# A change to a kernel

A Trainium2 kernel in raw Bass. Each change is traced through the code before it is run; then its result is given, and at the end why.

## The inputs

From the reference program:

~~~python
D_MODEL = 1024
BATCH = 1
SEQ = 256
DEPTH = 2
GRID_W = 64
A_HEADS = 4
A_DH = 64
B_HEADS = 8
B_DH = 64
NA_MAX_ROWS = 8
NA_COLS = 16
T5_BUCKETS = 32
T5_MAX_DIST = 128
Q_BLOCK = 128
C_HEADS = 4
C_DK = 128
C_DV = 256
C_GATE_RANK = 16
C_GATE_NORM = 16.0
C_CHUNK = 64
N_GROUPS = 4
EXP_PER_GROUP = 8
N_EXPERTS = N_GROUPS * EXP_PER_GROUP
TOP_K_IN_GROUP = 2
D_EXPERT = 512
EPS = 1e-6
MIX_WIDTH = A_HEADS * 2 * A_DH + B_HEADS * B_DH
EV_IN = 3 * A_HEADS * 2 * A_DH + 3 * B_HEADS * B_DH
OD_SIZES = (C_HEADS * C_DK, C_HEADS * C_DK, C_HEADS * C_DV, C_HEADS * C_DV, C_GATE_RANK, C_GATE_RANK)
OD_IN = sum(OD_SIZES)
N_EVEN = (DEPTH + 1) // 2
N_ODD = DEPTH // 2
kernel_name = "hybrid_diffattn_natten_gla_hmoe"
_drawn_inputs = setup_inputs
def setup_inputs(seed: int = 0) -> dict:
    key = jax.random.key(seed)
    ks = jax.random.split(key, 26)
    nrm = lambda k, shape, scale: jax.random.normal(k, shape, jnp.float32) * scale
    gain = lambda k, shape: 1.0 + nrm(k, shape, 0.02)
    return {
        'x': nrm(ks[0], (BATCH, SEQ, D_MODEL), 1.0),
        't5_bias': nrm(ks[1], (T5_BUCKETS, A_HEADS), 0.5),
        'norm_mix': gain(ks[2], (DEPTH, D_MODEL)),
        'norm_ffn': gain(ks[3], (DEPTH, D_MODEL)),
        'norm_final': gain(ks[4], (D_MODEL,)),
        'ev_w_in': nrm(ks[5], (N_EVEN, D_MODEL, EV_IN), D_MODEL ** -0.5),
        'ev_lambda': nrm(ks[6], (N_EVEN, 4, A_DH), 0.1),
        'ev_subln': gain(ks[7], (N_EVEN, 2 * A_DH)),
        'ev_rpb': nrm(ks[8], (N_EVEN, B_HEADS, 2 * NA_MAX_ROWS - 1, 2 * NA_COLS - 1), 0.5),
        'ev_w_out': nrm(ks[9], (N_EVEN, MIX_WIDTH, D_MODEL), MIX_WIDTH ** -0.5),
        'od_w_in': nrm(ks[10], (N_ODD, D_MODEL, OD_IN), D_MODEL ** -0.5),
        'od_w_gk_fwd': nrm(ks[11], (N_ODD, C_GATE_RANK, C_HEADS * C_DK), C_GATE_RANK ** -0.5),
        'od_b_gk_fwd': nrm(ks[12], (N_ODD, C_HEADS * C_DK), 0.1),
        'od_w_gk_bwd': nrm(ks[13], (N_ODD, C_GATE_RANK, C_HEADS * C_DK), C_GATE_RANK ** -0.5),
        'od_b_gk_bwd': nrm(ks[14], (N_ODD, C_HEADS * C_DK), 0.1),
        'od_out_norm': gain(ks[15], (N_ODD, C_DV)),
        'od_w_out': nrm(ks[16], (N_ODD, C_HEADS * C_DV, D_MODEL), (C_HEADS * C_DV) ** -0.5),
        'moe_w_grp': nrm(ks[17], (DEPTH, D_MODEL, N_GROUPS), D_MODEL ** -0.5),
        'moe_b_grp': nrm(ks[18], (DEPTH, N_GROUPS), 0.01),
        'moe_w_exp': nrm(ks[19], (DEPTH, D_MODEL, N_EXPERTS), D_MODEL ** -0.5),
        'moe_b_exp': nrm(ks[20], (DEPTH, N_EXPERTS), 0.01),
        'moe_w_gate': nrm(ks[21], (DEPTH, N_EXPERTS, D_MODEL, D_EXPERT), D_MODEL ** -0.5),
        'moe_w_up': nrm(ks[22], (DEPTH, N_EXPERTS, D_MODEL, D_EXPERT), D_MODEL ** -0.5),
        'moe_w_down': nrm(ks[23], (DEPTH, N_EXPERTS, D_EXPERT, D_MODEL), D_EXPERT ** -0.5),
    }
def setup_inputs(seed=0):
    import zlib
    import numpy as np
    out = dict(_drawn_inputs(seed))
    spreads = {}
    factors = {'norm_final': 2.869, 'od_b_gk_fwd': 2.71, 'od_out_norm': 3.193, 'moe_b_exp': 3.342}
    for name, (base, spread) in spreads.items():
        noise = np.random.default_rng([zlib.crc32(name.encode()), seed]).standard_normal(out[name].shape)
        drawn = base * np.exp(spread * noise) if base else spread * noise
        out[name] = __import__('jax').numpy.asarray(drawn.astype(out[name].dtype))
    for name, factor in factors.items():
        out[name] = (out[name] * factor).astype(out[name].dtype)
    return out
~~~

## The kernel

This version passes the check below. Parts that the changes do not touch are left out, as marked.

~~~python
from contextlib import ExitStack
import math
import concourse.bass as bass
import numpy as np
from concourse import mybir
OUTS = ["out"]
P = 128
F32 = mybir.dt.float32
I32 = mybir.dt.int32
ALU = mybir.AluOpType
ACT = mybir.ActivationFunctionType
AX_X = mybir.AxisListType.X
SEQ, D = 256, 1024
TILES = SEQ // P
KT = D // P
EPS = 1e-6
HALF = 512
# ... lines 18 to 21 left out
ROWS = SEQ // GRID_W
# ... lines 23 to 25 left out
C_HEADS, C_DK, C_DV, C_RANK, C_CHUNK = 4, 128, 256, 16, 64
C_GATE_NORM = 16.0
HUGE = 3.0e38
GROUPS, PER_GROUP, D_EXPERT = 4, 8, 512
EXPERTS = GROUPS * PER_GROUP
FAR = 1048576.0
FT = D_EXPERT // P
# ... lines 33 to 42 stand in the diff
EARLY_GROUPS = LIGHT_GROUPS - 1
HEAVY_ROUND = 2 * EARLY_GROUPS
ROUNDS = HEAVY_ROUND + 3
LAST = ROUNDS - 1
# ... lines 47 to 52 stand in the diff
SCRATCH = 1024
PARAMS = 5 * KT + 75
C_IDENT, C_TRIF, C_TRIB, C_RANKU, C_ONES, C_IOTA, C_CMASK, C_FALL, C_END = np.cumsum(
# ... lines 56 to 88 left out
    half, exact = T5_BUCKETS // 2, T5_BUCKETS // 4
# ... lines 90 to 94 left out
    at = P - 1 + np.arange(3 * P)[None, :] - np.arange(P)[:, None]
# ... lines 96 to 102 left out
        for rows, blocks in ((slice(0, EDGE_Q), (2 * t, 2 * t + 1)), (slice(EDGE_Q, P), (2, 1))):
# ... lines 104 to 111 left out
def parameters(a):
    def blocks(g):
# ... lines 114 to 119 left out
    return np.ascontiguousarray(np.concatenate(parts, axis=1))
# ... lines 121 to 126 left out
def out_units(w):
    return np.ascontiguousarray(w.reshape(KT, P, 2, HALF).transpose(2, 1, 0, 3).reshape(2, P, UNIT))
def low_rank_columns(w):
    out = np.zeros((P, KT, 32 + C_RANK), np.float32)
# ... lines 131 to 140 stand in the diff
                                ).reshape(layers, EXPERTS, P, UNIT)
def build(nc, A, out):
    ctx = ExitStack()
    with ctx:
        def sb(name, shape, dt=F32):
            return ctx.enter_context(nc.sbuf_tensor("sb_" + name, shape, dt))
        def sem(name):
            return ctx.enter_context(nc.semaphore(name))
        ctx.enter_context(nc.allow_non_contiguous_dma(reason="small strided constants"))
        x = sb("x", [P, TILES, D])
        hn = sb("hn", [P, TILES, D])
# ... lines 152 to 155 left out
        weights = sb("weights", [P, IN_UNITS * UNIT + ARENA])
        passes = sb("passes", [P, 2], I32)
        order = sb("order", [P, EXPERTS], I32)
# ... lines 159 to 168 stand in the diff
            assert used[0] <= ARENA, used[0]
            return arena[:, used[0] - n:used[0]]
        ident = cst[:, C_IDENT:C_IDENT + 128]
        tri = [cst[:, C_TRIF:C_TRIF + 128], cst[:, C_TRIB:C_TRIB + 128]]
        before = cst[:, C_RANKU:C_RANKU + 128]
# ... lines 174 to 198 left out
        wr = sb("wr", [P, 2, KT, 36])
        used[0] = 0
# ... lines 201 to 221 left out
        used[0] = 0
# ... lines 223 to 244 left out
        used[0] = 5 * UNIT
        hsel = hT
        sel = carve(TILES * GROUP_SLOTS).rearrange("p (t s) -> p t s", t=TILES)
        hid = carve(HALF)
        up_rows = arena[:, used[0]:used[0] + UNIT // 2]
# ... lines 250 to 263 left out
        squared = arena[:, used[0]:used[0] + HALF]
        rt_tmp = carve(2 * TILES * EXPERTS).rearrange("p (k e) -> p k e", e=EXPERTS)
        rt_new = carve(2 * TILES * EXPERTS).rearrange("p (k e) -> p k e", e=EXPERTS)
        rt_key = carve(EXPERTS)
        rt_heavy = carve(EXPERTS)
# ... lines 269 to 288 stand in the diff
        lead_loaded = sem("lead_loaded")
        cst_loaded = sem("cst_loaded")
# ... lines 291 to 295 left out
        gfin_psum, gfin_done = sem("gfin_psum"), sem("gfin_done")
# ... lines 297 to 310 left out
        x_done = sem("x_done")
        proj_psum = sem("proj_psum")
# ... lines 313 to 331 left out
        exp_route = sem("exp_route")
        mask_done = sem("mask_done")
# ... lines 334 to 344 stand in the diff
                self.early_sel = sem(name + "_early_sel")
                self.gselT_psum = sem(name + "_gselT_psum")
                self.gselT_done = sem(name + "_gselT_done")
                self.gath_psum = sem(name + "_gath_psum")
                self.hsel_done = sem(name + "_hsel_done")
                self.early_gath = sem(name + "_early_gath")
                self.early_hsel = sem(name + "_early_hsel")
                self.silu_done = sem(name + "_silu_done")
                self.hid_done = sem(name + "_hid_done")
                self.hidT_psum = sem(name + "_hidT_psum")
                self.hidT_done = sem(name + "_hidT_done")
                self.y0_psum = sem(name + "_y0_psum")
                self.y0_done = sem(name + "_y0_done")
# ... lines 358 to 365 stand in the diff
        GATHER_BANKS = (7, 5, 6, 7)
# ... lines 367 to 373 stand in the diff
        def halves_in(n):
            return OUT_ORDER + [(1, 1)] if n % 2 else TURN_ORDER[1]
# ... lines 376 to 405 left out
        def _(sp):
            rows_free = ((mixT_done, 2), (mixT_done, 6))
            arena_free = ((o_psum, 8 + B_PAIRS), (mixT_done, 2 + 4))
# ... lines 409 to 415 stand in the diff
                            sp.dma_start(unit[c][:, at:at + D], w_ins[layer][c][:, at:at + D]
                                         ).then_inc(first_full[b], 16)
                            at += D
                    sp.dma_start(unit[c][:, at:UNIT], w_ins[layer][c][:, at:UNIT]).then_inc(in_full[c], 16)
                    if layer == 0 and c == 2:
                        sp.dma_start(lamrow, A["ev_lambda"].rearrange("l a d -> l (a d)").partition_broadcast(P)
                                     ).then_inc(tables_loaded, 16)
                        sp.dma_start(spread.rearrange("p t n -> p (t n)"), A["token_spread"]).then_inc(tables_loaded, 16)
                        sp.dma_start(biasA.rearrange("p h c -> p (h c)"),
                                     A["distance_rows"].rearrange("p h c -> p (h c)")).then_inc(tables_loaded, 16)
                if layer == 0:
# ... lines 427 to 445 stand in the diff
                    sp.dma_start(wgk[at:at + C_RANK, :], A[w][0]).then_inc(gates_loaded, 16)
# ... lines 447 to 523 stand in the diff
                mixer_weights(layer)
# ... lines 525 to 530 left out
                with sp.If(extra > 0):
                    for kind in KINDS:
                        sp.wait_ge(main.used[kind], layer * ROUNDS + HEAVY_ROUND + 1)
# ... lines 534 to 537 left out
                    for kind in KINDS:
                        sp.wait_ge(more.used[kind], (past + extra) * ROUNDS + 1)
# ... lines 540 to 544 left out
            for t in range(TILES):
                for half in range(2):
                    cols = slice(half * HALF, (half + 1) * HALF)
                    sp.wait_ge(x_done, 2 * t + half + 1)
                    sp.dma_start(out[0, t * P:(t + 1) * P, cols], y[:, t, cols]).then_inc(out_stored, 16)
            sp.wait_ge(out_stored, 16 * TILES * 2)
        @block.gpsimd
        def _(gp):
            gp.memset(warm, 1.0).then_inc(gp_done, 1)
            gp.memset(dif[:, 0, 0:P], 0.0).then_inc(gp_done, 1)
            gp.wait_ge(lead_loaded, 16)
            gp.wait_ge(cst_loaded, 2 * 16)
# ... lines 557 to 559 left out
            gp.wait_ge(wr_scaled, 2)
            for t in range(TILES):
                rows = slice(64 * (1 - t), 64 * (2 - t))
                gp.wait_ge(proj0_done, 11 + t)
                if t:
# ... lines 565 to 571 stand in the diff
            act.dma_start(lead[:, 0:PARAMS + P], A["lead"]).then_inc(lead_loaded, 16)
            act.wait_ge(gp_done, 1)
            def square_sums(n):
                nc.scalar.activation(warm2, warm, ACT.Sqrt).then_inc(act_chain, 1)
                for k, (t, half) in enumerate(halves_in(n)):
# ... lines 577 to 581 left out
                    else:
                        act.wait_ge(main.x_added, 4 * ROUNDS * (n // 2) + (k + 1))
                    at = 4 * n + 2 * t + half
                    total = sumsq[:, at:at + 1]
                    cols = slice(half * HALF, (half + 1) * HALF)
                    if n % 2 and k == 3:
                        cols = slice(2 * QUARTER, 3 * QUARTER)
# ... lines 589 to 591 left out
                    nc.scalar.activation(scrap, x[:, t, cols], ACT.Square, accum_out=total).then_inc(sumsq_done, 1)
                    if n % 2 and k == 3:
                        cols = slice(3 * QUARTER, D)
# ... lines 595 to 721 left out
            def expert_round(s, n, group=None, rows=ROUND_SLOTS, first=False):
                act.wait_ge(s.used["gate"], n + (1 + s.started))
                nc.scalar.activation(hid[0:rows], psum[0:rows, 0], ACT.Silu).then_inc(s.silu_done, 1)
                if group is not None and not first:
                    gates_turned(s, group, rows)
                act.wait_ge(s.hidT_psum, n + 1)
                nc.scalar.activation(hidT[:, 0:FT * rows], psum[:, 4, 0:FT * rows], ACT.Copy).then_inc(s.hidT_done, 1)
                act.wait_ge(s.y0_psum, n + 1)
                nc.scalar.activation(ysel[0:rows, 0:HALF], psum[0:rows, 2], ACT.Copy).then_inc(s.y0_done, 1)
                if first:
                    gates_turned(s, group, rows)
# ... lines 733 to 739 left out
            def final_rounds(s, k):
                expert_round(s, k * ROUNDS + HEAVY_ROUND + 1, group=k * MOE_GROUPS + EARLY_GROUPS + 1)
                expert_round(s, k * ROUNDS + LAST)
                if s is main:
                    act.wait_ge(third_psum, k + 1)
                    nc.scalar.activation(ysel[0:ROUND_SLOTS, 2 * QUARTER:3 * QUARTER], psum[0:ROUND_SLOTS, LAST_BANKS[1], 0:QUARTER],
                                         ACT.Copy).then_inc(third_done, 1)
            for layer in range(2):
# ... lines 748 to 755 left out
                with act.If(extra > 0):
                    with act.Fori(0, extra) as it:
                        early_rounds(more, past + it)
                        final_rounds(more, past + it)
# ... lines 760 to 767 stand in the diff
        def _(dve):
            def chained(ins, wait=True, count=[0]):
                count[0] += 1
                ins.then_inc(dve_chain, 1)
                if wait:
                    dve.wait_ge(dve_chain, count[0])
            def unchained(ins):
                chained(ins, False)
            def mean_square(n, t):
                i = TILES * n + t
                first = 4 * n + 2 * t
                at = [halves_in(n).index((t, half)) for half in range(2)]
                part, last = ms_part[:, i:i + 1], sumsq[:, first + 1:first + 2]
# ... lines 781 to 783 left out
                dst = part if n % 2 and t else rms[:, i:i + 1]
# ... lines 785 to 801 left out
            def final_norm(t):
                i = TILES * 4 + t
# ... lines 804 to 810 stand in the diff
                    dve.wait_ge(hT_psum, stages(n) + k + 1)
# ... lines 812 to 820 left out
            def mixer0():
                def projected(i):
                    dve.wait_ge(proj_psum, i + 1)
                    c, half = i // 2, i % 2
                    bank = psum[:, i % 2]
# ... lines 826 to 829 left out
                    elif c == 4:
                        raw = bank.rearrange("p (k r i h w) -> p k h r i w", k=2, r=ROWS, i=2, h=2)
                        inv = inv_row[0].rearrange("p (r i h w) -> p h r i w", r=ROWS, i=2, h=2)
                        for k in range(2):
                            dst = qkT[:, 12 + 2 * half + k, :].rearrange("p (h i r w) -> p h r i w", h=2, i=2, r=ROWS)
# ... lines 835 to 837 left out
                    elif c == 3:
                        raw = bank.rearrange("p (b r w) -> p b r w", b=2, r=ROWS)
                        inv = inv_row_q.rearrange("p (r w) -> p r w", r=ROWS)
                        for at, cols in QUERY_PARTS:
                            n = ROWS * (cols.stop - cols.start)
                            dst = qkT[:, 8 + 2 * half:10 + 2 * half, at:at + n].rearrange("p b (r w) -> p b r w", r=ROWS)
# ... lines 844 to 1117 left out
            def choose(layer, t):
# ... lines 1119 to 1123 left out
                groups, gmax, first = logit[:, 0:4], rt_s[:, t, 0:1], rt_s[:, t, 7:8]
# ... lines 1125 to 1146 left out
            def route(layer):
# ... lines 1148 to 1151 left out
                for h in range(2):
                    es = slice(h * LIGHT, (h + 1) * LIGHT)
# ... lines 1154 to 1156 left out
                    V.tensor_scalar(sel[:, 1, slots], sel[:, 1, slots], inv_of(layer)[:, 1:2], None, ALU.mult
                                    ).then_inc((main.early_sel, main.sel_done)[h], 1)
# ... lines 1159 to 1172 left out
            def put_in_order(layer):
                V = nc.vector
                counts = psum[:, 2, 64:96]
# ... lines 1176 to 1190 stand in the diff
                chained(V.scalar_tensor_tensor(out=rt_key, in0=rt_heavy, scalar=-64.0, in1=iota[:, 0:EXPERTS],
                                               op0=ALU.mult, op1=ALU.add))
# ... lines 1193 to 1211 left out
            def reorder(layer):
                V = nc.vector
                here, one, two = (rt_from[:, i] for i in range(3))
# ... lines 1215 to 1413 left out
        def _(pe):
# ... lines 1415 to 1795 left out
            def gather_round(s, gn, after, h):
                pe.wait_ge(s.sel_done, gn * 2 + 1)
                for b in range(2):
                    bank = GATHER_BANKS[2 * h + b]
# ... lines 1800 to 1817 left out
            def scatter(s, n, h, half, rows=ROUND_SLOTS):
                pe.wait_ge((s.y0_done, s.y1_done)[half], n + 1)
                for t in range(TILES):
                    i = 2 * half + t
                    pe.wait_ge(s.x_added, n * 4 + (i + 3))
                    mm(psum[:, SCATTER_BANKS[i]], gselT[0:rows, h, t * P:(t + 1) * P],
                       ysel[0:rows, half * HALF:(half + 1) * HALF], True, True).then_inc(s.scat_psum, 1)
            def last_columns(s, k, n, h, us):
                def multiply(i, done_sem):
                    first, end = LAST_PARTS[i]
                    pe.wait_ge(last_full[i], 16 * LIGHT * (k + 1))
                    ws = [down_columns(u, first, end - first) for u in us]
# ... lines 1830 to 1835 left out
                    ins.then_inc(done_sem, 1)
                def scatter_quarter(q, banks, t, done_sem):
                    mm(psum[:, banks[t], 0:QUARTER], gselT[0:ROUND_SLOTS, h, t * P:(t + 1) * P],
                       ysel[0:ROUND_SLOTS, q * QUARTER:(q + 1) * QUARTER], True, True).then_inc(done_sem, 1)
# ... lines 1840 to 1848 left out
                for t in range(TILES):
# ... lines 1850 to 1884 stand in the diff
                            pe.wait_ge(s.hsel_done, gn * 4 + 4)
                        for e in range(experts):
# ... lines 1887 to 1895 stand in the diff
                        if q % 2 == 0:
                            pe.wait_ge(s.early_hsel, k * 2 + (q // 2 + 1))
# ... lines 1898 to 1931 stand in the diff
                    ins = nc.tensor.transpose(psum[:, 4, f * rows:(f + 1) * rows],
                                              hid[0:rows].rearrange("p (c f) -> p f c", f=FT)[:, f, :],
# ... lines 1934 to 1937 left out
                if ahead is not None:
# ... lines 1939 to 1949 stand in the diff
                    for half in range(2):
                        ws = [down_columns(u, 2 * half, 2) for u in us]
# ... lines 1952 to 1956 left out
                        ins.then_inc((s.y0_psum, s.used["down"])[half], 1)
# ... lines 1958 to 1961 left out
                if turn:
                    pe.wait_ge(s.gselT_done, gn + 1)
# ... lines 1964 to 1976 stand in the diff
                expert_round(s, k, HEAVY_ROUND, k * MOE_GROUPS + EARLY_GROUPS, 0, heavy=True, turn=True)
                for half in range(2):
                    scatter(s, k * ROUNDS + HEAVY_ROUND, 0, half, P)
            def final_rounds(s, k, columns=False):
                gn = k * MOE_GROUPS + EARLY_GROUPS + 1
                gather(s, gn, k * ROUNDS + HEAVY_ROUND + 1)
                if columns and k:
                    pe.wait_ge(gfin_done, 2)
# ... lines 1985 to 1989 left out
            for kind in KINDS:
                pe.sem_inc(more.used[kind], 1)
# ... lines 1992 to 1995 left out
            for layer in range(2):
# ... lines 1997 to 2004 left out
                with pe.If(extra > 0):
                    pe.wait_ge(main.x_added, 4 * (layer * ROUNDS + HEAVY_ROUND + 1) + 4)
# ... lines 2007 to 2009 left out
                    pe.wait_ge(more.x_added, (past + extra) * (4 * ROUNDS) + 4)
# ... lines 2011 to 2015 left out
def kernel(**inputs):
    import numpy as _np
    import concourse.bacc as _bacc
# ... lines 2019 to 2026 stand in the diff
    arrays["ev_w_in_units"] = by_unit(_np.asarray(inputs["ev_w_in"])[0], COL_UNITS[0])
    arrays["od_w_in_units"] = by_unit(_np.asarray(inputs["od_w_in"])[0], COL_UNITS[1])
# ... lines 2029 to 2036 left out
    A = {n: nc.dram_tensor(n, a.shape, F32, kind="ExternalInput").ap() for n, a in arrays.items()}
# ... lines 2038 to 2041 left out
~~~

## The check

Each version is built for the chip and then run in the instruction-level simulator with its race detector on. The run must end, and the outputs must be finite and agree with the reference within bounds. A version can fail by a data race, a semaphore race, a deadlock, NaN or inf, wrong values, a read of memory that it has not written, or a refusal by the build. The simulator fills memory that was never written with NaN and refuses most reads of bytes that still belong to an earlier tile.

## Change 1, to the kernel above

~~~diff
--- before.py
+++ after.py
@@ -33,10 +33,12 @@
 QUARTER = D // 4
 LAST_PARTS = ((0, 2), (2, 3), (3, 4))
 KINDS = ("gate", "up", "down")
+LAST_ROWS = ((0, 4), (4, 6), (6, 8))
 LIGHT, LIGHT_SLOTS = 3, 32
 HEAVY, HEAVY_SLOTS = 2, 64
 ROUND_SLOTS = LIGHT * LIGHT_SLOTS
 GROUP = 2 * LIGHT
+KNOWN = GROUP + 1
 GROUP_SLOTS = 2 * ROUND_SLOTS
 LIGHT_EXPERTS = EXPERTS - HEAVY
 LIGHT_GROUPS = LIGHT_EXPERTS // GROUP
@@ -47,6 +49,8 @@
 MOE_GROUPS = LIGHT_GROUPS + 1
 MAX_EXTRA = SEQ // LIGHT_SLOTS - 1
 UNIT = 8 * HALF
+PAIR = 2 * UNIT
+PAIR_QUARTER = PAIR // 4
 IN_UNITS = 6
 LOW = 2 * UNIT
 ARENA = 4 * UNIT + LOW
@@ -131,10 +135,10 @@
     for m, at in enumerate((0, 32)):
         out[:, :, at:at + C_RANK] = w[:, 3 * D + m * C_RANK:3 * D + (m + 1) * C_RANK].reshape(KT, P, C_RANK).transpose(1, 0, 2)
     return out.reshape(P, KT * (32 + C_RANK))
-def by_block(w):
-    layers = w.shape[0]
-    return np.ascontiguousarray(w.reshape(layers, EXPERTS, KT, P, D_EXPERT).transpose(0, 1, 3, 2, 4)
-                                ).reshape(layers, EXPERTS, P, UNIT)
+def pair_rows(gate, up):
+    layers = gate.shape[0]
+    both = np.stack([w.reshape(layers, EXPERTS, KT, P, D_EXPERT) for w in (gate, up)], axis=4)
+    return np.ascontiguousarray(both.transpose(0, 1, 3, 2, 4, 5)).reshape(layers, EXPERTS, P, PAIR)
 def by_quarter(w):
     layers = w.shape[0]
     return np.ascontiguousarray(w.reshape(layers, EXPERTS, P, FT, 4, QUARTER).transpose(0, 1, 2, 4, 3, 5)
@@ -159,10 +163,9 @@
         places = sb("places", [P, TILES, 8], mybir.dt.uint32)
         psum = ctx.enter_context(nc.psum_tensor("psum", [P, 8, HALF], F32))
         unit = [weights[:, u * UNIT:(u + 1) * UNIT] for u in range(IN_UNITS + 3)]
-        SLOT = {"gate": 0, "up": 3, "down": 6}
+        DOWN = IN_UNITS
         arena = weights[:, IN_UNITS * UNIT:]
-        held = arena[:, 3 * UNIT:4 * UNIT]
-        held_down = arena[:, 4 * UNIT:5 * UNIT]
+        pair = [weights[:, i * PAIR:(i + 1) * PAIR] for i in range(3)] + [arena[:, 3 * UNIT:5 * UNIT]]
         used = [0]
         def carve(n):
             used[0] += n
@@ -269,20 +272,17 @@
         rt_one = carve(2 * EXPERTS).rearrange("p (h e) -> p h e", h=2)
         rt_from = carve(3 * LIGHT_EXPERTS).rearrange("p (k e) -> p k e", k=3)
         rt_c = carve(20)
-        gfin = held[:, 0:D]
+        gfin = (wr.rearrange("p l b c -> p (l b c)")[:, 0:HALF], squared)
         y = hn
         moe_sum = hn
-        up_rows_of = (up_rows, hn.rearrange("p t n -> p (t n)"))
+        rows_place = (up_rows, hn.rearrange("p t n -> p (t n)"))
         in_full = [sem(f"in_full{c}") for c in range(IN_UNITS)]
         out_full = sem("out_full")
-        held_full = sem("held_full")
-        held_down_full = sem("held_down_full")
-        quarter_used, up_quarter_used, up_early_full = sem("quarter_used"), sem("up_quarter_used"), sem("up_early_full")
-        up_rows_full = sem("up_rows_full")
-        early_full = sem("early_full")
+        quarter_used = sem("quarter_used")
+        rows_full, rest_full = sem("rows_full"), sem("rest_full")
         first_full = [sem(f"first_full{b}") for b in range(2)]
         last_full = [sem(f"last_full{i}") for i in range(len(LAST_PARTS))]
-        last_up = [sem(f"last_up{h}") for h in range(2)]
+        last_rows = [sem(f"last_rows{i}") for i in range(len(LAST_ROWS))]
         third_psum, third_done, third_scat, third_added = (
             sem("third_psum"), sem("third_done"), sem("third_scat"), sem("third_added"))
         x_loaded = [sem(f"x_loaded{t}") for t in range(TILES)]
@@ -334,11 +334,11 @@
         rank_psum = sem("rank_psum")
         ordered, routed = sem("ordered"), sem("routed")
         class PassSems:
-            def __init__(self, name, started, apart, held):
+            def __init__(self, name, started, apart):
                 self.started = started
                 self.apart = apart
-                self.held = held
-                self.full = {kind: sem(f"{name}_{kind}_full") for kind in KINDS}
+                self.pair_full = [sem(f"{name}_pair{i}_full") for i in range(4)]
+                self.down_full = sem(f"{name}_down_full")
                 self.used = {kind: sem(f"{name}_{kind}_used") for kind in KINDS}
                 self.sel_made = sem(name + "_sel_made")
                 self.sel_done = sem(name + "_sel_done")
@@ -358,8 +358,11 @@
                 self.y1_done = sem(name + "_y1_done")
                 self.scat_psum = sem(name + "_scat_psum")
                 self.x_added = sem(name + "_x_added")
-        main = PassSems("main", 0, {"gate": 2, "up": LIGHT, "down": 2 + LIGHT}, {"gate": 2, "up": 0, "down": 2})
-        more = PassSems("more", 1, {"gate": 0, "up": 0, "down": 0}, {"gate": 0, "up": 0, "down": 0})
+        main = PassSems("main", 0, LIGHT)
+        more = PassSems("more", 1, 0)
+        def signals(s, place, r):
+            pieces = {(0, 2): 4, (1, 1): 4, (2, 0): 0, (2, 1): 3, (1, LAST): 0, (2, LAST): 0, (3, LAST): 0} if s is main else {}
+            return sum(pieces.get((place, q), 1) for q in range(r + 1) if place in pair_places(q))
         past_if = sem("past_if")
         shifted = sem("shifted")
         SCATTER_BANKS = (5, 6, 5, 6)
@@ -367,7 +370,19 @@
         PAIR_GATHER_BANKS = (7, 5, 6, 4)
         w_ins = [A["ev_w_in_units"], A["od_w_in_units"]]
         w_outs = [A["ev_w_out_units"], A["od_w_out_units"]]
-        OUT_UNITS = (3, 4)
+        OUT_UNITS = (4, 5)
+        def pair_places(r):
+            if r == HEAVY_ROUND:
+                return 0, 1
+            if r == HEAVY_ROUND + 1:
+                return 2, 3, 0
+            if r == LAST:
+                return 1, 2, 3
+            return 3 if r % 2 else 0, 1, 2
+        def round_before(r, place):
+            return max([q for q in range(r) if place in pair_places(q)], default=-1)
+        def pair_blocks(place):
+            return pair[place].rearrange("p (j k n) -> p k j n", k=2, j=KT)
         OUT_ORDER = [(1, 0), (0, 0), (0, 1)]
         OUT_TURN_BANK = {(1, 0): 0, (0, 0): 1, (0, 1): 0}
         TURN_ORDER = [[(0, 0), (0, 1), (1, 0), (1, 1)], [(0, 0), (1, 0), (0, 1), (1, 1)]]
@@ -409,7 +424,7 @@
             def mixer_weights(layer):
                 for c in range(IN_UNITS):
                     if layer == 1:
-                        sp.wait_ge(main.used[KINDS[c // 3]], ROUNDS)
+                        sp.wait_ge(main.used["up"], round_before(ROUNDS, c // 2) + 1)
                     at = 0
                     if layer == 0 and c == 0:
                         for b in range(2):
@@ -427,19 +442,20 @@
                     sp.dma_start(wr.rearrange("p l b c -> p (l b c)"), A["router"]).then_inc(cst_loaded, 16)
                     sp.dma_start(cst[:, P:C_END], A["cst"]).then_inc(cst_loaded, 16)
                     sp.dma_start(biasB.rearrange("p v n -> p (v n)"), A["window_bias"]).then_inc(biasB_loaded, 16)
-                for c in range(LIGHT):
-                    sp.wait_ge(proj_psum, 2 * IN_UNITS * layer + 2 * c + 2)
-                    known(layer, "gate", c, unit[SLOT["gate"] + c], main.full["gate"])
+                for c in range(2):
+                    sp.wait_ge(proj_psum, 2 * IN_UNITS * layer + 2 * (2 * c + 1) + 2)
+                    known(layer, "pair", c, pair[c], main.pair_full[c])
                     if layer and c == 0:
-                        half_rows(layer, "up", 0, 0, up_rows_of[0], up_rows_full)
+                        pair_quarter(layer, 2, 0, rows_place[0], rows_full)
                 for h, c in enumerate(OUT_UNITS):
                     sp.wait_ge(proj_psum, 2 * IN_UNITS * layer + 2 * c + 2)
                     sp.dma_start(unit[c], w_outs[layer][h]).then_inc(out_full, 16)
                     if layer and h == 0:
                         sp.wait_ge(cum_psum, C_HEADS)
                         sp.wait_ge(qe_done, 2 * C_HEADS)
-                        known(layer, "down", 0, unit[SLOT["down"]], main.full["down"])
+                        known(layer, "down", 0, unit[DOWN], main.down_full)
             def gate_weights():
+                sp.wait_ge(main.used["up"], ROUNDS)
                 sp.dma_start(wgf.rearrange("p j c -> p (j c)"), A["od_low_rank"]).then_inc(gates_loaded, 16)
                 for m, (w, b) in enumerate((("od_w_gk_fwd", "od_b_gk_fwd"), ("od_w_gk_bwd", "od_b_gk_bwd"))):
                     at = m * GATE_ROW
@@ -447,77 +463,64 @@
                     sp.dma_start(wgk[at + C_RANK:at + C_RANK + 1, :], A[b]).then_inc(gates_loaded, 16)
             def known(layer, kind, e, dst, done_sem):
                 sp.dma_start(dst, A["moe_w_" + kind][layer, e]).then_inc(done_sem, 16)
-            def half_rows(layer, kind, e, half, dst, done_sem):
-                src = A["moe_w_" + kind][layer, e]
-                sp.dma_start(dst, src[:, half * (UNIT // 2):(half + 1) * (UNIT // 2)]).then_inc(done_sem, 16)
+            def pair_quarter(layer, e, q, dst, done_sem):
+                at = slice(q * PAIR_QUARTER, (q + 1) * PAIR_QUARTER)
+                sp.dma_start(dst, A["moe_w_pair"][layer, e][:, at]).then_inc(done_sem, 16)
             def expert_at(place):
                 return sp.value_load(order[0:1, place:place + 1], min_val=0, max_val=EXPERTS - 1)
             def first_round(layer):
-                sp.wait_ge(proj_psum, 2 * IN_UNITS * layer + 12)
-                known(layer, "up", 2, unit[SLOT["up"] + 2], main.full["up"])
                 sp.wait_ge(*arena_free[layer])
                 for k in range(layer, LIGHT):
-                    known(layer, "down", k, unit[SLOT["down"] + k], main.full["down"])
-                known(layer, "gate", LIGHT, held, held_full)
-                known(layer, "down", LIGHT, held_down, held_down_full)
+                    known(layer, "down", k, unit[DOWN + k], main.down_full)
+                known(layer, "pair", LIGHT, pair[3], main.pair_full[3])
                 if layer == 0:
-                    half_rows(layer, "up", 0, 0, up_rows_of[0], up_rows_full)
+                    pair_quarter(layer, 2, 0, rows_place[0], rows_full)
                 sp.wait_ge(*rows_free[layer])
-                half_rows(layer, "up", 1, 0, up_rows_of[1], up_rows_full)
-                for k, groups in enumerate((2, 5)):
+                pair_quarter(layer, 2, 1, rows_place[1], rows_full)
+                for groups, e, half, done_sem in ((2, 2 + LIGHT, 0, main.pair_full[2]), (5, 2, 1, rest_full)):
+                    at = slice(half * UNIT, (half + 1) * UNIT)
                     sp.wait_ge(out_psum, 5 * layer + groups)
-                    half_rows(layer, "up", k, 1, unit[SLOT["up"] + k][:, UNIT // 2:UNIT], main.full["up"])
-                    half_rows(layer, "up", LIGHT + k, 0, unit[SLOT["up"] + k][:, 0:UNIT // 2], up_early_full)
+                    sp.dma_start(pair[2][:, at], A["moe_w_pair"][layer, e][:, at]).then_inc(done_sem, 16)
             def second_round(layer):
-                for part in range(4):
-                    rows = slice(part * 2 * HALF, (part + 1) * 2 * HALF)
-                    for kind, used, early, first in (("gate", quarter_used, held_full, 1),
-                                                     ("up", up_quarter_used, up_early_full, 2 if part < 2 else 0)):
-                        if part < 3:
-                            sp.wait_ge(used, 3 * layer + part + 1)
-                        else:
-                            sp.wait_ge(main.used[kind], layer * ROUNDS + 1)
-                        for k in range(first, LIGHT):
-                            src = A["moe_w_" + kind][layer, LIGHT + k]
-                            sp.dma_start(unit[SLOT[kind] + k][:, rows], src[:, rows]
-                                         ).then_inc(main.full[kind] if part == 3 else early, 16)
+                for q in range(4):
+                    at = slice(q * PAIR_QUARTER, (q + 1) * PAIR_QUARTER)
+                    if q < 3:
+                        sp.wait_ge(quarter_used, 3 * layer + q + 1)
+                    else:
+                        sp.wait_ge(main.used["up"], layer * ROUNDS + 1)
+                    pair_quarter(layer, LIGHT + 1, q, pair[1][:, at], main.pair_full[1])
+                    if q >= 2:
+                        pair_quarter(layer, LIGHT + 2, q, pair[2][:, at], main.pair_full[2])
+                    pair_quarter(layer, GROUP, q, pair[0][:, at], main.pair_full[0])
+                sp.wait_ge(main.used["down"], layer * ROUNDS + 1)
+                for k in range(LIGHT):
+                    known(layer, "down", LIGHT + k, unit[DOWN + k], main.down_full)
                 sp.wait_ge(ordered, layer + 1)
-                e = expert_at(GROUP)
-                for kind in ("gate", "down"):
-                    if kind == "down":
-                        sp.wait_ge(main.used["down"], layer * ROUNDS + 1)
-                        for k in range(1, LIGHT):
-                            known(layer, "down", LIGHT + k, unit[SLOT["down"] + k], main.full["down"])
-                    src = A["moe_w_" + kind][layer][bass.ds(e, 1)].rearrange("e p n -> p (e n)")
-                    sp.dma_start(unit[SLOT[kind]], src).then_inc(early_full, 16)
             def later_round(layer, s, n, r, columns=False):
                 if r == HEAVY_ROUND:
                     es = [expert_at(LIGHT_EXPERTS + k) for k in range(HEAVY)]
                 else:
                     place = (r if r < HEAVY_ROUND else r - 1) * LIGHT
                     es = [expert_at(place + k) for k in range(LIGHT)]
-                for kind in KINDS:
-                    sp.wait_ge(s.used[kind], n)
-                    w = A["moe_w_" + kind][layer]
-                    if columns and kind == "up":
-                        for half in range(2):
-                            at = slice(half * 4 * HALF, (half + 1) * 4 * HALF)
-                            for k, e in enumerate(es):
-                                src = w[bass.ds(e, 1)].rearrange("e p n -> p (e n)")
-                                sp.dma_start(unit[SLOT[kind] + k][:, at], src[:, at]).then_inc(last_up[half], 16)
-                        continue
-                    if columns and kind == "down":
-                        for i, (first, end) in enumerate(LAST_PARTS):
-                            at = slice(first * FT * QUARTER, end * FT * QUARTER)
-                            for k, e in enumerate(es):
-                                src = w[bass.ds(e, 1)].rearrange("e p n -> p (e n)")
-                                sp.dma_start(unit[SLOT[kind] + k][:, at], src[:, at]).then_inc(last_full[i], 16)
-                        continue
+                w = A["moe_w_pair"][layer]
+                for i, (first, end) in enumerate(LAST_ROWS if columns else ((0, KT),)):
+                    at = slice(first * 2 * HALF, end * 2 * HALF)
+                    for k, (e, place) in enumerate(zip(es, pair_places(r))):
+                        if s is main and r == 2 and k == 0:
+                            continue
+                        if i == 0:
+                            sp.wait_ge(s.used["up"], n - r + round_before(r, place) + 1)
+                        src = w[bass.ds(e, 1)].rearrange("e p n -> p (e n)")
+                        sp.dma_start(pair[place][:, at], src[:, at]
+                                     ).then_inc(last_rows[i] if columns else s.pair_full[place], 16)
+                sp.wait_ge(s.used["down"], n)
+                w = A["moe_w_down"][layer]
+                for i, (first, end) in enumerate(LAST_PARTS if columns else ((0, 4),)):
+                    at = slice(first * FT * QUARTER, end * FT * QUARTER)
                     for k, e in enumerate(es):
-                        if s is main and r == 2 and k == 0 and kind != "up":
-                            continue
                         src = w[bass.ds(e, 1)].rearrange("e p n -> p (e n)")
-                        sp.dma_start(unit[SLOT[kind] + k], src).then_inc(s.full[kind], 16)
+                        sp.dma_start(unit[DOWN + k][:, at], src[:, at]
+                                     ).then_inc(last_full[i] if columns else s.down_full, 16)
             for t in range(TILES):
                 sp.dma_start(x[:, t], A["x"][0, t * P:(t + 1) * P, :]).then_inc(x_loaded[t], 16)
             for layer in range(2):
@@ -565,7 +568,7 @@
                     gp.wait_ge(mid_done, t)
                 gp.tensor_copy(Vmid[rows], V0[rows, t, HALF:D]).then_inc(mid_done, 1)
             for layer in range(2):
-                gp.wait_ge(up_quarter_used, 3 * layer + 2)
+                gp.wait_ge(quarter_used, 3 * layer + 2)
                 gp.memset(moe_sum[:, :, :], 0.0).then_inc(sum_cleared, 1)
         @block.scalar
         def _(act):
@@ -760,8 +763,7 @@
                 if layer:
                     for half in range(2):
                         act.wait_ge(gfin_psum, half + 1)
-                        nc.scalar.activation(gfin[:, half * HALF:(half + 1) * HALF], psum[:, half], ACT.Copy
-                                             ).then_inc(gfin_done, 1)
+                        nc.scalar.activation(gfin[half], psum[:, half], ACT.Copy).then_inc(gfin_done, 1)
                 final_rounds(main, layer)
             square_sums(4)
         @block.vector
@@ -804,7 +806,7 @@
                 for half in range(2):
                     cols = slice(half * HALF, (half + 1) * HALF)
                     nc.vector.scalar_tensor_tensor(out=y[:, t, cols], in0=x[:, t, cols], scalar=rrms[:, i:i + 1],
-                                                   in1=gfin[:, cols], op0=ALU.mult, op1=ALU.mult).then_inc(x_done, 1)
+                                                   in1=gfin[half], op0=ALU.mult, op1=ALU.mult).then_inc(x_done, 1)
             def gains(layer):
                 n = 2 * layer
                 for k, (t, r) in enumerate(halves_in(n)):
@@ -1176,15 +1178,14 @@
                 dve.wait_ge(rank_psum, 3 * layer + 3)
                 col = [rt_c[:, i:i + 1] for i in range(8)]
                 top1, top2, lo, hi, least, load = col[0:6]
-                late = slice(GROUP, EXPERTS)
-                n_late = EXPERTS - GROUP
+                late = slice(KNOWN, EXPERTS)
                 chained(V.scalar_tensor_tensor(out=rt_key[:, late], in0=counts[:, late], scalar=float(EXPERTS),
                                                in1=iota[:, late], op0=ALU.mult, op1=ALU.add))
                 chained(V.tensor_reduce(top1, rt_key[:, late], AX_X, ALU.max))
                 chained(V.scalar_tensor_tensor(out=rt_heavy[:, late], in0=rt_key[:, late], scalar=top1,
                                                in1=rt_key[:, late], op0=ALU.is_lt, op1=ALU.mult))
                 chained(V.tensor_reduce(top2, rt_heavy[:, late], AX_X, ALU.max))
-                chained(V.memset(rt_heavy[:, 0:GROUP], 0.0))
+                chained(V.memset(rt_heavy[:, 0:KNOWN], 0.0))
                 chained(V.tensor_scalar(rt_heavy[:, late], rt_key[:, late], top2, None, ALU.is_ge))
                 chained(V.tensor_tensor(rt_key, rt_heavy, iota[:, 0:EXPERTS], ALU.mult))
                 chained(V.tensor_reduce(hi, rt_key, AX_X, ALU.max))
@@ -1850,35 +1851,27 @@
                     scatter_quarter(3, FOURTH_BANKS, t, s.scat_psum)
                 if k == 0:
                     turn_h(1, halves_in(2)[0:2])
-            def expert_round(s, k, r, gn, h, heavy=False, holds=False, first=False, frees=False, prior=True, turn=False, ahead=None,
+            def expert_round(s, k, r, gn, h, g=None, heavy=False, first=False, frees=False, prior=True, turn=False, ahead=None,
                              columns=False):
                 n = k * ROUNDS + r
                 experts, slots = (HEAVY, HEAVY_SLOTS) if heavy else (LIGHT, LIGHT_SLOTS)
                 rows = experts * slots
                 after_heavy = not heavy and isinstance(r, int) and r > HEAVY_ROUND
-                def arrived(kind):
-                    apart = s.apart[kind]
-                    loads = k * (EXPERTS - apart) + (r * LIGHT + experts)
+                here = pair_places(r if g is None else 2 + h)
+                def pairs_arrived():
+                    for place in here:
+                        loads = k * signals(s, place, LAST) + signals(s, place, r if g is None else 2 + h)
+                        if g is not None:
+                            loads = loads + (g - 1) * (2 if place in (1, 2) else 1)
+                        pe.wait_ge(s.pair_full[place], loads * 16)
+                def down_arrived():
+                    loads = k * (EXPERTS - s.apart) + (r * LIGHT + experts)
                     if after_heavy:
                         loads = loads - (LIGHT - HEAVY)
-                    if holds:
-                        loads = loads - s.held[kind] // 2
-                    elif not first:
-                        loads = loads - s.held[kind]
-                    pe.wait_ge(s.full[kind], loads * 16)
-                def expand(kind, bank):
-                    ws = [unit[SLOT[kind] + e].rearrange("p (j n) -> p j n", j=KT) for e in range(experts)]
-                    if kind == "gate" and holds:
-                        pe.wait_ge(held_full, 16 * (1 + 3 * (LIGHT - 1)) * (k + 1))
-                        ws[0] = held.rearrange("p (j n) -> p j n", j=KT)
-                    if kind == "up" and holds:
-                        pe.wait_ge(up_early_full, 16 * (2 + 1 + 1 + LIGHT) * (k + 1))
-                    by_rows = columns and kind == "up"
-                    if not by_rows:
-                        arrived(kind)
-                    for j in range(KT):
-                        if by_rows and j % 4 == 0:
-                            pe.wait_ge(last_up[j // 4], 16 * LIGHT * (k + 1))
+                    pe.wait_ge(s.down_full, loads * 16)
+                def expand(kind, bank, blocks=range(KT)):
+                    ws = [pair_blocks(place)[:, bank] for place in here]
+                    for j in blocks:
                         if kind == "gate" and h == 0 and j % 2 == 0:
                             pe.wait_ge(s.hsel_done, gn * 4 + (j // 2 + 1))
                         elif kind == "gate" and h and j == 0:
@@ -1887,9 +1880,14 @@
                             at = h * rows + e * slots
                             ins = mm(psum[slots * e:slots * (e + 1), bank], hsel[:, j, at:at + slots], ws[e][:, j, :],
                                      j == 0, j == KT - 1)
-                    ins.then_inc(s.used[kind], 1)
+                    if blocks[-1] == KT - 1:
+                        ins.then_inc(s.used[kind], 1)
                 def expand_first():
-                    first_rows = [rows.rearrange("p (j n) -> p j n", j=KT // 2) for rows in up_rows_of]
+                    first_rows = [v.rearrange("p (j k n) -> p k j n", k=2, j=2) for v in rows_place]
+                    for place in here[:2] if frees else here:
+                        pe.wait_ge(s.pair_full[place], (k * signals(s, place, LAST) + 1) * 16)
+                    if frees:
+                        pe.wait_ge(rows_full, 32 * (k + 1))
                     for q in range(4):
                         if q in (1, 2):
                             gather_pair(s, gn, k * ROUNDS, q + 1, k)
@@ -1898,34 +1896,40 @@
                         else:
                             pe.wait_ge(s.hsel_done, gn * 4 + (q // 2 + 1))
                         for bank, kind in enumerate(("gate", "up")):
-                            if q == 0:
-                                arrived(kind)
-                                if kind == "up" and frees:
-                                    pe.wait_ge(up_rows_full, 32 * (k + 1))
+                            if frees and q == 2 and kind == "gate":
+                                pe.wait_ge(rest_full, 16 * (k + 1))
                             for j in (2 * q, 2 * q + 1):
                                 for e in range(LIGHT):
-                                    w = unit[SLOT[kind] + e].rearrange("p (j n) -> p j n", j=KT)
-                                    if kind == "up" and frees and e < 2 and j < KT // 2:
-                                        w = first_rows[e]
+                                    w = pair_blocks(here[e])[:, bank, j]
+                                    if frees and e == 2 and q < 2:
+                                        w = first_rows[q][:, bank, j % 2]
                                     ins = mm(psum[LIGHT_SLOTS * e:LIGHT_SLOTS * (e + 1), bank],
-                                             hsel[:, j, e * LIGHT_SLOTS:(e + 1) * LIGHT_SLOTS], w[:, j, :],
+                                             hsel[:, j, e * LIGHT_SLOTS:(e + 1) * LIGHT_SLOTS], w,
                                              j == 0, j == KT - 1)
                             if q == 3:
                                 ins.then_inc(s.used[kind], 1)
-                            elif frees:
-                                ins.then_inc((quarter_used, up_quarter_used)[bank], 1)
+                            elif frees and kind == "up":
+                                ins.then_inc(quarter_used, 1)
                 if first:
                     expand_first()
-                else:
-                    expand("gate", 0)
-                if prior:
+                elif columns:
                     scatter(s, n - 1, 1 - h, 0)
                     scatter(s, n - 1, 1 - h, 1)
+                    for i, (begin, end) in enumerate(LAST_ROWS):
+                        pe.wait_ge(last_rows[i], 16 * LIGHT * (k + 1))
+                        for bank, kind in enumerate(("gate", "up")):
+                            expand(kind, bank, range(begin, end))
+                else:
+                    pairs_arrived()
+                    expand("gate", 0)
+                    if prior:
+                        scatter(s, n - 1, 1 - h, 0)
+                        scatter(s, n - 1, 1 - h, 1)
                 if turn and not first:
                     turn_gates(s, gn, rows)
                 if first:
                     keep_warm(384, bank=5)
-                else:
+                elif not columns:
                     expand("up", 1)
                 pe.wait_ge(s.hid_done, n + 1)
                 for f in range(FT):
@@ -1939,11 +1943,8 @@
                     gather(s, gn + 1, n, ahead)
                 pe.wait_ge(s.hidT_done, n + 1)
                 if not columns:
-                    arrived("down")
-                us = [unit[SLOT["down"] + e] for e in range(experts)]
-                if holds:
-                    pe.wait_ge(held_down_full, 16 * (k + 1))
-                    us[0] = held_down
+                    down_arrived()
+                us = [unit[DOWN + e] for e in range(experts)]
                 if columns:
                     last_columns(s, k, n, h, us)
                 else:
@@ -1964,13 +1965,12 @@
             def early_rounds(s, k, held_gate=False):
                 def group(g, first=False, last=False):
                     gn = k * MOE_GROUPS + g
-                    expert_round(s, k, g * 2, gn, 0, first=first, frees=first and held_gate, prior=not first, turn=True)
-                    expert_round(s, k, g * 2 + 1, gn, 1, ahead=P if last else GROUP_SLOTS, holds=first and held_gate)
+                    looped = None if isinstance(g, int) else g
+                    expert_round(s, k, g * 2, gn, 0, g=looped, first=first, frees=first and held_gate, prior=not first, turn=True)
+                    expert_round(s, k, g * 2 + 1, gn, 1, g=looped, ahead=P if last else GROUP_SLOTS)
                 for b in range(2):
                     gather_pair(s, k * MOE_GROUPS, k * ROUNDS, b, k)
                 group(0, first=True)
-                if held_gate:
-                    pe.wait_ge(early_full, 32 * (k + 1))
                 with pe.Fori(1, EARLY_GROUPS - 1) as g:
                     group(g)
                 group(EARLY_GROUPS - 1, last=True)
@@ -2019,8 +2019,7 @@
     from concourse.bass_utils import run_bass_kernel_spmd as _run
     nc = _bacc.Bacc("TRN2", target_bir_lowering=False, num_devices=1, dynamic_dma_scratch_size=SCRATCH)
     arrays = {n: _np.ascontiguousarray(inputs[n]) for n in _INS}
-    for kind in ("gate", "up"):
-        arrays["moe_w_" + kind] = by_block(_np.asarray(inputs["moe_w_" + kind]))
+    arrays["moe_w_pair"] = pair_rows(_np.asarray(inputs["moe_w_gate"]), _np.asarray(inputs["moe_w_up"]))
     arrays["moe_w_down"] = by_quarter(_np.asarray(inputs["moe_w_down"]))
     router = _np.concatenate([inputs["moe_w_grp"], inputs["moe_w_exp"]], axis=2)
     arrays["router"] = _np.ascontiguousarray(router.reshape(2, KT, P, 36).transpose(2, 0, 1, 3)).reshape(P, 2 * KT * 36)
~~~

### Trace

1. Hunks in order.
- Constants: `LAST_ROWS`, `KNOWN` = 7, `PAIR` = 8192, `PAIR_QUARTER` = 2048.
- `pair_rows` interleaves gate and up per row block.
- `pair[0..2]` cover units 0..5, `pair[3]` is arena 3U..5U, and `DOWN` = 6.
- `gfin` moves to `wr` and `squared`; semaphores are replaced.
- `PassSems` gets `pair_full[4]` and `down_full`; `signals`, `pair_places`, `round_before` are new; `OUT_UNITS` = (4, 5).
- SP: `mixer_weights`, out weights, `gate_weights`, `first_round`, `second_round`, `later_round`.
- GpSimd waits on `quarter_used`; Act writes `gfin[half]`; DVE reads it; `late` starts at 7.
- PE: `expert_round`, `expand_first`, `early_rounds`. Host: `moe_w_pair`.

2. Layout. The stack at axis 4 gives (layer, E, KT, P, 2, 512), and the transpose gives (layer, E, P, KT, 2, 512). `"p (j k n) -> p k j n"` with k=2 matches. `[:, bank]` picks gate for bank 0 and up for bank 1. A quarter of 2048 columns holds two j blocks with both kinds. `first_rows[q][:, bank, j % 2]` therefore reads j = 2q, 2q+1. `up_rows` has UNIT//2 = 2048 columns and flattened `hn` has 2048. Shapes close.

3. Places. LIGHT_GROUPS = 5, EARLY_GROUPS = 4, HEAVY_ROUND = 8, ROUNDS = 11, LAST = 10. `return 3 if r % 2 else 0, 1, 2` parses as a tuple whose first item is conditional. Even rounds give (0,1,2), odd (3,1,2), round 8 (0,1), round 9 (2,3,0), round 10 (1,2,3). Every round has as many places as experts.

4. Do the main counts match the DMAs?
- Place 0: the known load gives 1, expert GROUP in quarters gives 4, rounds 4, 6, 8, 9 give one each: 9. `signals` gives 1+4+1+1+1+1 = 9.
- Place 1: 1, then 4 quarters, then rounds 2..8 give 7: 12. `signals`: 1+4+7+0 = 12.
- Place 2: expert 5's first half 1, quarters 2 and 3 give 2, rounds 2..7 give 6, round 9 gives 1: 10. `signals`: 0+3+6+1+0 = 10.
- Place 3: rounds 1, 3, 5, 7, 9: 5. Equal.
- Down: 32 per layer less the last three is 29 = EXPERTS - `s.apart`, and `down_arrived` subtracts one after the heavy round. Equal.

5. The looped group. At g=1, h=0 the places want 5, 6 and 4 signals, which are the totals after round 2. At g=2 places 1 and 2 gain 2 and place 0 gains 1, matching rounds 3 and 4. At h=1 place 3 wants 2 and then 3. The last group passes an int, so `looped` is None and r = 6, 7 are direct. For `more` every piece counts 1 and the same sums hold.

6. Can another increment satisfy a wait? Place 1 waits 16 in round 0. Its quarters are issued only after `quarter_used`, which follows that wait on PE. Place 2 waits 48 in round 1 and only three DMAs can have signalled; the round 2 load waits `main.used["up"]` >= 2. `last_rows[i]` collects three DMAs per layer. `rest_full` and `rows_full` want their full totals. Closed.

7. Overwrites in rounds 0 and 1. Expert 2's quarters 0 and 1 sit in `up_rows` and `hn`, its second half in unit 5. Unit 4 takes expert 5's first half after out group 2 and unit 5 is written after group 5, in the order the two output halves are consumed. Quarter 2 of `pair[2]` is rewritten after `quarter_used` reaches 3, meaning q = 2 with both kinds finished. Quarter 3 waits `used["up"]`. Only "up" increments now, but it is issued after gate, and the Trainium skill's TensorE page states that matmuls start and complete in program order. The GpSimd memset of `hn` waits for 2, after q = 1, the last reader of `rows_place[1]`.

8. Later overwrites. Round 3 place 3 waits base+2, after round 1. Round 9 place 0 waits base+9, after the heavy round; places 2 and 3 wait base+8. Round 10 waits base+9 for place 1 and base+10 for 2 and 3. These waits are made at i = 0, ahead of the i = 1, 2 DMAs on the same issuer. Down slots wait `used["down"]` >= n. If the extra-pass n carries the one already posted by `pe.sem_inc`, the formula shifts correctly; the call line is left out.

9. Mixer sharing. `pair[0]` is loaded after proj_psum 4 and `pair[1]` after 8, so both units of each are consumed. Units 4 and 5 wait 10 and 12. For layer 1, `round_before(11, 0)` = 9 gives 10, and places 1 and 2 give 11. Round 10 does not use place 0, so that early load is safe. `pair[3]` waits `arena_free` as `held` did, ends at 5U, and `hsel` begins at 5U.

10. Does `sp.wait_ge(main.used["up"], ROUNDS)` in `gate_weights` deadlock? It is met once SP has issued round 10's pair loads. The call line is left out. Placed after layer 0's rounds or beside `mixer_weights(1)`, it is met; the printed lines show no earlier call.

11. The columns round. Both kinds run over blocks 0..3, 4..5, 6..7, with j == 0 starting each bank and j == 7 stopping it. `used[kind]` increments only when the range ends at 7. Scatter now precedes them but waits only on round n-1 results. Banks 0 and 1 were drained, since round n-1 passed `hid_done` on PE before its transposes. Act may read bank 0 while PE writes bank 1: different banks. Safe.

12. Ordering of experts. Place 6 must hold expert 6, because its pair is loaded without `order`. With `late` = 7.. and `rt_heavy[:, 0:KNOWN]` zeroed, neither heavy expert lies below 7, so compaction leaves place 6 alone. All 32 columns of `rt_heavy` are written before the multiply. Its down block still comes through `order` after `ordered`. `n_late` has no printed reader left.

13. `gfin`. `wr` has 2·8·36 = 576 columns, enough for 512. Layer 1's router weights are read before selection, and so before the early rounds that Act passes first. `squared` overlays the `rt_` scratch; that is safe if nothing from it is still used once `gfin[1]` is written. The readers of `rt_new` and `squared` in the final part are left out. The printed `square_sums` writes `scrap`, which the printed lines do not define; no other printed write overwrites `gfin[1]`.

14. Semaphores: seven single ones become three, two become three, and each pass gains two, so the net is one more. SBUF does not grow.

15. The riskiest new accesses are the split load of expert 2 over expert 5 in `pair[2]`, closed by `sp.wait_ge(quarter_used, 3 * layer + q + 1)` and `rest_full`, and `gfin[1]` over routing scratch, closed only as far as the printed lines go. No printed line yields a fault, so the forecast is a pass, with a race on `squared` as the leading alternative.

Verdict before the run: it passes the check (chance of passing: 77 in 100).

### Result

The version passed the check. It also gave the right result on a Trainium2 chip.

## Why change 1 passed

A near version failed with a semaphore race:

~~~text
SemaphoreRace: PE (I-12124) waits for semaphore $204 main_pair_full >= 64, which can be met by SP (I-140) (incremented it to 48), SP (I-146) (incremented it to 64) and also by SP (I-146) (incremented it to 64), SP (I-195) (incremented it to 80): on hardware the wait may pass after either.
~~~

From that version to this one (the hunks that bear on the fault; 9 others are left out):

~~~diff
--- before.py
+++ after.py
@@ -337,9 +335,9 @@
         ordered, routed = sem("ordered"), sem("routed")
         class PassSems:
-            def __init__(self, name, started, apart, held):
+            def __init__(self, name, started, apart):
                 self.started = started
                 self.apart = apart
-                self.held = held
-                self.full = {kind: sem(f"{name}_{kind}_full") for kind in LOADS}
+                self.pair_full = [sem(f"{name}_pair{i}_full") for i in range(4)]
+                self.down_full = sem(f"{name}_down_full")
                 self.used = {kind: sem(f"{name}_{kind}_used") for kind in KINDS}
                 self.sel_made = sem(name + "_sel_made")
@@ -361,6 +359,9 @@
                 self.scat_psum = sem(name + "_scat_psum")
                 self.x_added = sem(name + "_x_added")
-        main = PassSems("main", 0, {"pair": 2 + 2 * LIGHT, "down": LIGHT}, {"pair": 2 + LIGHT, "down": 0})
-        more = PassSems("more", 1, {"pair": 0, "down": 0}, {"pair": 0, "down": 0})
+        main = PassSems("main", 0, LIGHT)
+        more = PassSems("more", 1, 0)
+        def signals(s, place, r):
+            pieces = {(0, 2): 4, (1, 1): 4, (2, 0): 0, (2, 1): 3, (1, LAST): 0, (2, LAST): 0, (3, LAST): 0} if s is main else {}
+            return sum(pieces.get((place, q), 1) for q in range(r + 1) if place in pair_places(q))
         past_if = sem("past_if")
         shifted = sem("shifted")
@@ -444,5 +445,5 @@
                 for c in range(2):
                     sp.wait_ge(proj_psum, 2 * IN_UNITS * layer + 2 * (2 * c + 1) + 2)
-                    known(layer, "pair", c, pair[c], main.full["pair"])
+                    known(layer, "pair", c, pair[c], main.pair_full[c])
                     if layer and c == 0:
                         pair_quarter(layer, 2, 0, rows_place[0], rows_full)
@@ -511,5 +513,5 @@
                         src = w[bass.ds(e, 1)].rearrange("e p n -> p (e n)")
                         sp.dma_start(pair[place][:, at], src[:, at]
-                                     ).then_inc(last_rows[i] if columns else s.full["pair"], 16)
+                                     ).then_inc(last_rows[i] if columns else s.pair_full[place], 16)
                 sp.wait_ge(s.used["down"], n)
                 w = A["moe_w_down"][layer]
@@ -1856,15 +1858,16 @@
                 rows = experts * slots
                 after_heavy = not heavy and isinstance(r, int) and r > HEAVY_ROUND
-                def arrived(kind):
-                    apart = s.apart[kind]
-                    loads = k * (EXPERTS - apart) + (r * LIGHT + experts)
+                here = pair_places(r if g is None else 2 + h)
+                def pairs_arrived():
+                    for place in here:
+                        loads = k * signals(s, place, LAST) + signals(s, place, r if g is None else 2 + h)
+                        if g is not None:
+                            loads = loads + (g - 1) * (2 if place in (1, 2) else 1)
+                        pe.wait_ge(s.pair_full[place], loads * 16)
+                def down_arrived():
+                    loads = k * (EXPERTS - s.apart) + (r * LIGHT + experts)
                     if after_heavy:
                         loads = loads - (LIGHT - HEAVY)
-                    if kind == "pair" and first and s is main:
-                        loads = loads - 1
-                    elif not first:
-                        loads = loads - s.held[kind]
-                    pe.wait_ge(s.full[kind], loads * 16)
-                here = pair_places(r) if isinstance(r, int) else pair_places(h)
+                    pe.wait_ge(s.down_full, loads * 16)
                 def expand(kind, bank, blocks=range(KT)):
                     ws = [pair_blocks(place)[:, bank] for place in here]
@@ -1917,8 +1921,5 @@
                             expand(kind, bank, range(begin, end))
                 else:
-                    if holds:
-                        pe.wait_ge(second_full, 16 * 8 * (k + 1))
-                    else:
-                        arrived("pair")
+                    pairs_arrived()
                     expand("gate", 0)
                     if prior:
@@ -1965,11 +1966,10 @@
                 def group(g, first=False, last=False):
                     gn = k * MOE_GROUPS + g
-                    expert_round(s, k, g * 2, gn, 0, first=first, frees=first and held_gate, prior=not first, turn=True)
-                    expert_round(s, k, g * 2 + 1, gn, 1, ahead=P if last else GROUP_SLOTS, holds=first and held_gate)
+                    looped = None if isinstance(g, int) else g
+                    expert_round(s, k, g * 2, gn, 0, g=looped, first=first, frees=first and held_gate, prior=not first, turn=True)
+                    expert_round(s, k, g * 2 + 1, gn, 1, g=looped, ahead=P if last else GROUP_SLOTS)
                 for b in range(2):
                     gather_pair(s, k * MOE_GROUPS, k * ROUNDS, b, k)
                 group(0, first=True)
-                if held_gate:
-                    pe.wait_ge(third_full, 16 * 4 * (k + 1))
                 with pe.Fori(1, EARLY_GROUPS - 1) as g:
                     group(g)
~~~

The risky point is that pair loads are released place by place: `round_before(r, place) + 1` lets a load for a later round start before PE has waited for the current one. In round 3, place 3 was last used in round 1, so its own wait is `used["up"]` >= 2, the same as for the round 2 loads of places 1 and 2; the wait on `used["down"]` that SP passes in between asks for no round later than round 1.

The near version counted all of these on one `s.full["pair"]`. Experts 0 and 1 give 32, and round 2's two loads give 48 and 64. PE's round 2 wait is (2*3 + 3 - 5)*16 = 64, while round 3's place 3 load can already bring the count to 80. The message's 48, 64 and 80 fit this; which loads I-140, I-146 and I-195 are is likely, not named.

Here `.then_inc(last_rows[i] if columns else s.pair_full[place], 16)` and `pe.wait_ge(s.pair_full[place], loads * 16)` count each place alone. Round 2 waits for 80, 96 and 64 on places 0, 1 and 2. Round 3's place 1 load needs `used["up"]` >= 3, which PE raises only after those waits; its place 3 load touches another semaphore. The rule comes from the message; the Trainium skill's DMA page gives the same hazard for DMAs in flight sharing one semaphore.

The trace in hindsight. The forecast was right. Steps 4 to 6, with the gates in step 8, decided it: totals of 9, 12, 10 and 5 signals, 29 down loads, and loop waits of 5, 6 and 4 all recount. Step 6 tested stray increments only for rounds 0 and 1 and the side semaphores; it never set round 3's early place 3 load beside round 2's wait, the overlap the near version fell over. Step 15 accordingly named other accesses as riskiest. Step 9 has one false detail: `hsel = hT` is not carved there, and the buffer that the printed lines place at 5U is `sel`; `pair[3]` still ends where that carving starts. Steps 8, 10 and 13 rested on left-out lines in part; the pass settles, for the simulator run and the one chip run, that `gate_weights` does not hang and that no race on `gfin[1]` was reported.

To carry over. When buffers shared by one load counter become free one at a time, check for every wait whether a load for a later round can already be in flight on that semaphore, ordered neither after the wait nor after the increments that the wait counts; if it can, count each buffer on its own semaphore and gate its next load behind the wait's consumer.
